# A change to a kernel

A Trainium2 kernel in Tile. Each change is traced through the code before it is run; then its result is given, and at the end why.

## The inputs

From the reference program:

~~~python
D_MODEL = 1024
BATCH = 1
SEQ = 256
DEPTH = 2
CONV_WIDTH = 512
CONV_A_K = 3
N_HEADS = 8
HEAD_DIM = 64
ATTN_WIDTH = N_HEADS * HEAD_DIM
ROT_DIM = HEAD_DIM // 4
ROPE_THETA = 500000.0
MOBA_BLOCK = 256
MOBA_TOPK = 3
Q_CHUNK = 64
LRU_WIDTH = 512
LRU_BLOCKS = 8
LRU_BLOCK_DIM = LRU_WIDTH // LRU_BLOCKS
CONV_C_K = 4
LRU_C = 8.0
N_BRANCHES = 3
IN_COLS = 3 * CONV_WIDTH + 3 * ATTN_WIDTH + 2 * LRU_WIDTH + N_BRANCHES * D_MODEL
D_FF = 2816
N_EXPERTS = 8
TOP_K = 2
EXPERT_FF = 3584
EPS = 1e-6
NEG = -1e30
kernel_name = "hybrid_gated_conv_moba_rglru_moe"
_drawn_inputs = setup_inputs
def setup_inputs(seed: int = 0) -> dict:
    key = jax.random.key(seed)
    ks = iter(jax.random.split(key, 32))
    L = DEPTH
    n_dense = (DEPTH + 1) // 2
    n_moe = DEPTH // 2
    def nrm(shape, fan_in):
        return jax.random.normal(next(ks), shape, jnp.float32) * (fan_in ** -0.5)
    def gain(shape):
        return 1.0 + 0.02 * jax.random.normal(next(ks), shape, jnp.float32)
    def bias(shape):
        return 0.02 * jax.random.normal(next(ks), shape, jnp.float32)
    a0 = jax.random.uniform(next(ks), (L, LRU_WIDTH), jnp.float32, 0.9, 0.999)
    return {
        "x": jax.random.normal(next(ks), (BATCH, SEQ, D_MODEL), jnp.float32),
        "norm_mix": gain((L, D_MODEL)),
        "w_in": nrm((L, D_MODEL, IN_COLS), D_MODEL),
        "conv_a_w": nrm((L, CONV_A_K, CONV_WIDTH), CONV_A_K),
        "wo_a": nrm((L, CONV_WIDTH, D_MODEL), CONV_WIDTH),
        "q_norm": gain((L, HEAD_DIM)),
        "k_norm": gain((L, HEAD_DIM)),
        "wo_b": nrm((L, ATTN_WIDTH, D_MODEL), ATTN_WIDTH),
        "conv_c_w": nrm((L, CONV_C_K, LRU_WIDTH), CONV_C_K),
        "conv_c_b": bias((L, LRU_WIDTH)),
        "rg_w_r": nrm((L, LRU_BLOCKS, LRU_BLOCK_DIM, LRU_BLOCK_DIM), LRU_BLOCK_DIM),
        "rg_b_r": bias((L, LRU_WIDTH)),
        "rg_w_i": nrm((L, LRU_BLOCKS, LRU_BLOCK_DIM, LRU_BLOCK_DIM), LRU_BLOCK_DIM),
        "rg_b_i": bias((L, LRU_WIDTH)),
        "rg_lambda": jnp.log(a0 / (1.0 - a0)),
        "wo_c": nrm((L, LRU_WIDTH, D_MODEL), LRU_WIDTH),
        "w_o": nrm((L, D_MODEL, D_MODEL), D_MODEL),
        "norm_ffn": gain((L, D_MODEL)),
        "ffn_w_gate": nrm((n_dense, D_MODEL, D_FF), D_MODEL),
        "ffn_w_up": nrm((n_dense, D_MODEL, D_FF), D_MODEL),
        "ffn_w_down": nrm((n_dense, D_FF, D_MODEL), D_FF),
        "moe_router": nrm((n_moe, D_MODEL, N_EXPERTS), D_MODEL),
        "moe_w_gate": nrm((n_moe, N_EXPERTS, D_MODEL, EXPERT_FF), D_MODEL),
        "moe_w_up": nrm((n_moe, N_EXPERTS, D_MODEL, EXPERT_FF), D_MODEL),
        "moe_w_down": nrm((n_moe, N_EXPERTS, EXPERT_FF, D_MODEL), EXPERT_FF),
    }
def setup_inputs(seed=0):
    import zlib
    import numpy as np
    out = dict(_drawn_inputs(seed))
    spreads = {}
    factors = {'q_norm': 4.356, 'k_norm': 6.474, 'rg_b_r': 8.0, 'rg_b_i': 6.767}
    for name, (base, spread) in spreads.items():
        noise = np.random.default_rng([zlib.crc32(name.encode()), seed]).standard_normal(out[name].shape)
        drawn = base * np.exp(spread * noise) if base else spread * noise
        out[name] = __import__('jax').numpy.asarray(drawn.astype(out[name].dtype))
    for name, factor in factors.items():
        out[name] = (out[name] * factor).astype(out[name].dtype)
    return out
~~~

## The kernel

This version passes the check below. Parts that the changes do not touch are left out, as marked.

~~~python
from collections import deque
import numpy as np
import concourse.bass as bass
import concourse.tile as tile
from concourse import mybir
from concourse._compat import with_exitstack
F32 = mybir.dt.float32
FR = mybir.dt.float32r
I32 = mybir.dt.int32
AF = mybir.ActivationFunctionType
OP = mybir.AluOpType
AX = mybir.AxisListType
PSUM = bass.MemoryType.PSUM
P = 128
D = 1024
KT = 8
S = 256
L = 2
NH = 8
NE = 8
F1 = 2816
FT1 = F1 // P
F2 = 3584
NC2 = F2 // 512
EPS = 1e-6
CAP = 128
RAWS = 6
AHEAD = 2
RATE = 1.75
K_ID, K_SUT, K_IOTA, K_MASK = 0, 128, 256, 384
K_COS = 640
K_SIN = 896
K_HSEL = 1152
K_TRI = 1154
K_N = 1218
Q_NM = 0
Q_NF = 16
Q_CA = 32
Q_CC = 56
Q_CB = 88
Q_BR = 96
Q_BI = 104
Q_LAM = 112
Q_QK = 120
Q_RT = 128
Q_N = 192
SWAP = list(range(8, 16)) + list(range(8)) + list(range(16, 32))
XA, BA, CA, QQ, KK, VV, XC, GC, GATE = range(9)
def _b(ap, pos, shape):
    return ap.unsqueeze(pos).to_broadcast(shape)
@with_exitstack
def trunk(ctx, tc, xt, cst, par, rgw, w_in, w_br, w_o, f_gu, f_d, m_g, m_u, m_d, out):
    nc = tc.nc
    dve, act, pe = nc.vector, nc.scalar, nc.tensor
    const = ctx.enter_context(tc.tile_pool(name="const", bufs=1))
    state = ctx.enter_context(tc.tile_pool(name="state", bufs=1))
    raws = ctx.enter_context(tc.tile_pool(name="raws", bufs=6))
    parts = ctx.enter_context(tc.tile_pool(name="parts", bufs=3))
    acts = ctx.enter_context(tc.tile_pool(name="acts", bufs=2))
    xT = state.tile([P, KT, S], F32, tag="xT", name="xT")
    par_t = const.tile([P, Q_N], F32, name="par_t")
    cst_t = const.tile([P, K_N], F32, name="cst_t")
    ones = const.tile([P, P], F32, name="ones")
# ... lines 64 to 68 left out
    ident = cst_t[:, K_ID:K_ID + P]
# ... lines 70 to 76 left out
    router = par_t[:, Q_RT:Q_RT + 64].rearrange("p (k e) -> p k e", k=KT)
    eps_t = const.tile([P, 1], F32, name="eps_t")
    dve.memset(eps_t, EPS)
    sp2 = const.tile([P, 8], F32, name="sp2")
    sp4 = const.tile([P, 8], F32, name="sp4")
    hb = const.tile([P, 16], F32, name="hb")
    def softplus_consts():
        lam = par_t[:, Q_LAM:Q_LAM + 8]
        dve.tensor_scalar(hb, par_t[:, Q_BR:Q_BR + 16], 0.5, None, OP.mult)
        t = [const.tile([P, 8], F32, name=f"spt{i}") for i in range(5)]
# ... lines 87 to 89 left out
        act.activation(e, a, AF.Exp, scale=-1.0)
# ... lines 91 to 104 left out
    U, H = 1024, 2048
    def load(raw, src, o, n, pieces=1):
        n = min(n - o, H)
        step = n // pieces
        for i in range(0, n, step):
            nc.sync.dma_start(raw[:, i:i + step], src[:, o + i:o + i + step])
        return raw
    def unit():
        return raws.tile([P, H], F32, tag="raw", name="raw")
    def tiles(src, n, new=unit, pieces=1):
        st = {}
        def get(i):
            o = i * U
            if o % H == 0:
                st["raw"] = load(new(), src, o, n, pieces)
            return split(st["raw"], o % H, min(U, n - o))
        return get
    def split(raw, o, n):
        hi = parts.tile([P, U], FR, tag="whi", name="whi")
        lo = parts.tile([P, U], FR, tag="wlo", name="wlo")
        r = raw[:, o:o + n]
        act.copy(hi[:, :n], r)
        dve.tensor_tensor(lo[:, :n], r, hi[:, :n].bitcast(F32), OP.subtract)
        return hi, lo
    def mm3(ps, wh, wl, at, xh, xl, first, last):
        n = len(xh)
        for k in range(n):
            w = wh[:, (at + k) * P:(at + k + 1) * P]
            pe.matmul(ps, w, xh[k], start=first and k == 0, stop=False)
            pe.matmul(ps, w, xl[k], start=False, stop=False)
        for k in range(n):
            pe.matmul(ps, wl[:, (at + k) * P:(at + k + 1) * P], xh[k], start=False, stop=last and k == n - 1)
    def split_act(hi, lo, src, scale=None):
        if scale is None:
            act.copy(hi, src)
            dve.tensor_tensor(lo, src, hi.bitcast(F32), OP.subtract)
        else:
            act.activation(hi, src, AF.Copy, scale=scale)
            dve.scalar_tensor_tensor(lo, src, scale, hi.bitcast(F32), OP.mult, OP.subtract)
    psums = []
    def bank(tag, bufs, name):
        return psums[-1].tile([P, 512], F32, tag=tag, bufs=bufs, name=name)
    def bank2(tag, bufs, name):
        return bank(tag, bufs, name).rearrange("p (a b) -> p a b", a=2)
    class Flow:
        def __init__(self):
            self.ahead = deque()
            self.queue = deque()
            self.lag = []
            self.rate, self.due = 1.0, 0.0
        def push(self, *fs):
            self.queue.extend(fs)
        def soon(self, *fs):
            self.lag.extend(fs)
        def settle(self):
            while self.lag:
                lag, self.lag = self.lag, []
                for f in lag:
                    f()
        def flush(self, n=None):
            while self.queue and (n is None or n > 0):
                self.queue.popleft()()
                n = None if n is None else n - 1
        def until(self, mark):
            while mark not in done:
                self.queue.popleft()()
        def step(self, prep, mm, fill=1):
            self.ahead.append((prep(), mm, fill))
            if len(self.ahead) > AHEAD:
                self.run()
        def run(self):
            w, mm, fill = self.ahead.popleft()
            lag, self.lag = self.lag, []
            mm(w)
            for f in lag:
                f()
            self.due = min(self.due + self.rate, 3.0)
            self.flush(int(self.due))
            self.due -= int(self.due)
        def end(self):
            while self.ahead:
                self.run()
    flow = Flow()
    done = set()
    def blocks(src, nk, xs, evac, pieces=1, fill=1):
        st = {}
        get = tiles(src, nk * 512, pieces=pieces)
        def mm(i):
            def f(w):
                xh, xl = ([x[:, k] for k in range(nk)] if not isinstance(x, list) else x for x in xs())
                hi, lo = w
                n = U // (nk * P)
                for b in range(n):
                    blk_ = i * n + b
                    if blk_ % 2 == 0:
                        st["ps"] = bank2("mm", 4, "ps_mm")
                    mm3(st["ps"][:, blk_ % 2], hi, lo, b * nk, xh, xl, True, True)
                    if blk_ % 2 == 1:
                        evac(blk_ // 2, st["ps"])
            return f
        for i in range(nk * 512 // U):
            flow.step(lambda i=i: get(i), mm(i), fill)
    class Norm:
        def __init__(self, col):
            self.g = par_t[:, col:col + KT]
            self.xh = acts.tile([P, KT, S], FR, tag="hh", name="xgh")
            self.xl = acts.tile([P, KT, S], FR, tag="hl", name="xgl")
            self.ps = bank("sm", 3, "ps_st")
        def pair(self, j):
            for k in (2 * j, 2 * j + 1):
                split_act(self.xh[:, k], self.xl[:, k], xT[:, k], self.g[:, k:k + 1])
            sq = acts.tile([P, 2, S], F32, tag="sq", bufs=2, name="sq")
            act.activation(sq, xT[:, 2 * j:2 * j + 2], AF.Square)
            def sums():
                for b in range(2):
                    pe.matmul(self.ps[:, :S], ones, sq[:, b], start=j + b == 0, stop=j == 3 and b == 1)
            flow.soon(sums)
        def finish(self):
            rstd = acts.tile([P, S], F32, tag="rstd", name="rstd")
            act.activation(rstd, self.ps[:, :S], AF.Sqrt, bias=eps_t, scale=1.0 / D)
            dve.reciprocal(rstd, rstd)
            self.rstd, self._rb = rstd, _b(rstd, 1, [P, 2, S])
        @property
        def rb(self):
            return self._rb
        def raw_parts(self):
            return self.xh, self.xl
        def parts(self):
            return self.hh, self.hl
        def normed(self):
            def one(j):
                def f():
                    if j == 0:
                        self.hh = acts.tile([P, KT, S], FR, tag="hh", name="nh")
                        self.hl = acts.tile([P, KT, S], FR, tag="hl", name="nl")
                    t = acts.tile([P, 2, S], F32, tag="sq", bufs=2, name="xr")
                    dve.tensor_tensor(t, xT[:, 2 * j:2 * j + 2], self.rb, OP.mult)
                    for b in range(2):
                        k = 2 * j + b
                        split_act(self.hh[:, k], self.hl[:, k], t[:, b], self.g[:, k:k + 1])
                return f
            return [one(j) for j in range(4)]
    class Norms:
        def __init__(self, col):
            self.col = col
        def pair(self, j):
            if j == 0:
                self.norm = Norm(self.col)
            self.norm.pair(j)
            if j == 3:
                flow.soon(self.norm.finish)
    def mixer(l, norm, mp):
        def t2(name, bufs=2, dt=F32):
            return mp.tile([P, 2, S], dt, tag=name, bufs=bufs, name=name)
        rg_t = mp.tile([P, 2, 4, P], F32, tag="rg", name="rg")
        act.dma_start(rg_t, rgw[l])
        late, lateA = [], []
        xcp = mp.tile([P, 4, S + 3], F32, tag="xcp", name="xcp")
# ... lines 263 to 267 left out
        def ev_xc(j, ps):
            act.copy(xcp[:, 2 * j:2 * j + 2, 3:S + 3], ps)
            def conv():
                for b in range(2):
                    f = 2 * j + b
                    o = xcv[j][:, b]
                    act.activation(o, xcp[:, f, 3:S + 3], AF.Identity, bias=ccb[:, f:f + 1], scale=ccw[:, 3, f:f + 1])
                    for k in range(3):
                        dve.scalar_tensor_tensor(o, xcp[:, f, k:k + S], ccw[:, k, f:f + 1], o, OP.mult, OP.add)
            late.append(conv)
        def ev_gc(j, ps):
            g = gl[j]
            act.copy(g, ps)
            def gelu():
                w = t2("gw", 1)
                act.activation(w, g, AF.Square, scale=0.044715 ** 0.5)
                dve.scalar_tensor_tensor(w, w, 1.0, g, OP.add, OP.mult)
                act.activation(w, w, AF.Tanh, scale=0.7978845608028654)
                dve.scalar_tensor_tensor(g, w, 1.0, g, OP.add, OP.mult)
            late.append(gelu)
        co = {}
        def recur(j):
            st = {}
            def gates():
                z = [bank2("sm", 3, "ps_z") for _ in range(2)]
                tr, ti = t2("l1", 1), t2("l2", 1)
                for i, t in ((0, tr), (1, ti)):
                    for b in range(2):
                        pe.matmul(z[i][:, b], rg_t[:, i, 2 * j + b], xcv[j][:, b], start=True, stop=True)
                    for b in range(2):
                        c = 8 * i + 4 * l + 2 * j + b
                        act.activation(t[:, b], z[i][:, b], AF.Tanh, bias=hb[:, c:c + 1], scale=0.5)
                st.update(tr=tr, ti=ti)
# ... lines 301 to 314 left out
            def scan():
                a, w, ti, tr = st["a"], st["w"], st["ti"], st["tr"]
                dve.tensor_tensor(ti, ti, w, OP.mult)
                for b in range(2):
                    dve.tensor_tensor_scan(tr[:, b], a[:, b], ti[:, b], 0.0, op0=OP.mult, op1=OP.add)
                dve.scalar_tensor_tensor(ti, gl[j], 0.25, tr, OP.mult, OP.mult)
                if j == 0:
                    co["h"] = mp.tile([P, 4, S], FR, tag="brh", bufs=2, name="ch")
                    co["l"] = mp.tile([P, 4, S], FR, tag="brl", bufs=2, name="cl")
                split_act(co["h"][:, 2 * j:2 * j + 2], co["l"][:, 2 * j:2 * j + 2], ti)
                if j == 1:
                    done.add(f"c{l}")
# ... lines 327 to 331 left out
        def ev_qk(i):
            gain = par_t[:, Q_QK + 4 * l + 2 * i:Q_QK + 4 * l + 2 * i + 2]
            def ev(j, ps):
                sh = t2("gt", 3)
                sq = t2("gt", 3)
                r = mp.tile([P, 2, S], F32, tag=f"qk{i}{j}", name=f"qk{i}{j}")
                act.activation(sq, ps, AF.Square)
                dve.stream_shuffle(sh, ps, SWAP)
                dve.scalar_tensor_tensor(r, ps, gain[:, 0:1], _b(cosT, 1, [P, 2, S]), OP.mult, OP.mult)
                def sums():
                    for b in range(2):
                        for tt in range(2):
                            f = 2 * j + b
                            pe.matmul(ps_s[:, i, tt, 2 * f:2 * f + 2], sq[:, b, tt * P:tt * P + P], hsel, start=True, stop=True)
# ... lines 346 to 350 left out
        rqk = mp.tile([P, 2, 2, 8], F32, tag="rqk", name="rqk")
        rq = rqk[:, 0]
        def qk_stats():
            act.activation(rqk, ps_s, AF.Sqrt, bias=eps_t)
            dve.reciprocal(rqk, rqk)
            kx = mp.tile([P, 2, 8, 64], F32, tag="xcp", name="kx")
            for t in range(2):
                act.copy(kx[:, t], _b(rqk[:, 1, t], 2, [P, 8, 64]))
            cv["kx"] = kx
        def k_scale(j):
            def f():
                pk = bank2("sm", 3, "ps_k")
                for b in range(2):
                    f_ = 2 * j + b
                    for t in range(2):
                        w = cv["kx"][:, t, 2 * f_:2 * f_ + 2].rearrange("p h d -> p (h d)")
                        pe.matmul(pk[:, b, t * P:t * P + P], w, ident, start=True, stop=True)
                dve.tensor_tensor(qk[1][j], qk[1][j], pk, OP.mult)
            return f
        v = mp.tile([P, 2, 512], F32, tag="v", name="v")
        def values():
            st = {}
            get = tiles(w_in[l, VV], 4096)
            def mm(i):
                def f(w):
                    hi, lo = w
                    if i == 0:
                        st["ps"] = [bank("mm", 4, "ps_v") for _ in range(2)]
                    hh, hl = norm.raw_parts()
                    for t in range(2):
                        ts = slice(t * P, t * P + P)
                        for xs, w in ((hh, hi), (hl, hi), (hh, lo)):
                            for k in (2 * i, 2 * i + 1):
                                o = (k % 2) * 512
                                pe.matmul(st["ps"][t], xs[:, k, ts], w[:, o:o + 512], start=k == 0 and w is hi and xs is hh,
                                          stop=k == KT - 1 and w is lo)
                    if i == 3:
                        ps, rt = bank("sm", 3, "ps_t"), mp.tile([P, 2], F32, tag="rt", name="rt")
                        for t in range(2):
                            pe.matmul(ps[:, t:t + 1], norm.rstd[:, t * P:t * P + P], ident[:, 0:1], start=True, stop=True)
                        dve.tensor_copy(rt, ps[:, 0:2])
                        for t in range(2):
                            act.activation(v[:, t], st["ps"][t], AF.Copy, scale=rt[:, t:t + 1])
# ... lines 394 to 396 left out
        def ev_xa(j, ps):
            if j == 0:
                cv["xa"] = [t2("xa") for _ in range(2)]
                cv["ua"] = mp.tile([P, 4, S + 2], F32, tag="ua", name="ua")
                nc.gpsimd.memset(cv["ua"][:, :, 0:2], 0.0)
                cv["ah"] = mp.tile([P, 4, S], FR, tag="brh", bufs=2, name="ah")
                cv["al"] = mp.tile([P, 4, S], FR, tag="brl", bufs=2, name="al")
            dve.tensor_tensor(cv["xa"][j], ps, norm.rb, OP.mult)
# ... lines 405 to 408 left out
            def conv():
                for b in range(2):
                    f = 2 * j + b
                    o = xa[j][:, b]
                    act.activation(o, ua[:, f, 2:S + 2], AF.Copy, scale=caw[:, 2, f:f + 1])
                    for k in range(2):
                        dve.scalar_tensor_tensor(o, ua[:, f, k:k + S], caw[:, k, f:f + 1], o, OP.mult, OP.add)
            def out():
                dve.tensor_tensor(xa[j], xa[j], cv["ba", j], OP.mult)
                split_act(cv["ah"][:, 2 * j:2 * j + 2], cv["al"][:, 2 * j:2 * j + 2], xa[j])
                if j == 1:
                    done.add(f"a{l}")
            lateA.extend([conv, out])
        def ev_ba(j, ps):
            cv["ba", j] = t2(f"l{j + 1}", 1)
            dve.tensor_tensor(cv["ba", j], ps, norm.rb, OP.mult)
        bo = {}
        def head(h):
# ... lines 427 to 429 left out
            def scores():
# ... lines 431 to 434 left out
                sm = mp.tile([P, 384], F32, tag="sm", bufs=2, name="sm")
                mx = mp.tile([P, 6], F32, tag="mx", bufs=4, name="mx")
# ... lines 437 to 448 left out
            def turn():
                pt = bank("sm", 3, "ps_pt")
                for i in range(3):
                    pe.transpose(pt[:, i * P:i * P + P], st["sm"][:, i * P:i * P + P], ident)
                st["pT"] = mp.tile([P, 384], F32, tag="pT", bufs=2, name="pT")
                act.copy(st["pT"], pt[:, 0:384])
            def values():
# ... lines 456 to 462 left out
                if h == 0:
                    bo["h"] = mp.tile([P, 4, S], FR, tag="brh", bufs=2, name="bh")
                    bo["l"] = mp.tile([P, 4, S], FR, tag="brl", bufs=2, name="bl")
# ... lines 466 to 470 left out
        mg = mp.tile([P, KT, S], F32, tag="mg", name="mg")
        mo = {}
        def branch(i, n, ys, mark=None):
            sig = {}
            for hf in range(2):
                def ev_g(j, ps):
                    t = t2("gt", 3)
                    act.activation(t, ps, AF.Tanh, scale=0.5)
                    sig[j] = t
                def ev_y(j, ps, hf=hf):
                    q = 4 * hf + 2 * j
                    m = mg[:, q:q + 2]
                    if n == 0:
                        dve.scalar_tensor_tensor(m, sig[j], 1.0, ps, OP.add, OP.mult)
                    else:
                        dve.scalar_tensor_tensor(sig[j], sig[j], 1.0, ps, OP.add, OP.mult)
                        dve.tensor_tensor(m, m, sig[j], OP.add)
                    if n == 2:
                        if q == 0:
                            mo["h"] = acts.tile([P, KT, S], FR, tag="hh", name="mh")
                            mo["l"] = acts.tile([P, KT, S], FR, tag="hl", name="ml")
                        split_act(mo["h"][:, q:q + 2], mo["l"][:, q:q + 2], m, 0.5)
                blocks(w_in[l, GATE + 2 * i + hf], KT, norm.parts, ev_g)
                if mark is not None:
                    flow.until(mark)
                blocks(w_br[l, i, hf], 4, ys, ev_y)
# ... lines 497 to 505 left out
        blocks(w_in[l, CA], KT, norm.parts, ev_ca)
        flow.push(qk_stats, k_scale(0), k_scale(1))
        hs = [head(h) for h in range(NH)]
        hq = [hs[h - i][i] for h in range(NH + 2) for i in range(3) if 0 <= h - i < NH]
        flow.push(*hq[:3])
        flow.rate = RATE
        blocks(w_in[l, XC], KT, norm.parts, ev_xc)
        flow.push(*lateA)
        blocks(w_in[l, GC], KT, norm.parts, ev_gc)
        flow.push(*hq[3:15])
        lq = [lambda i=i: late[i]() for i in range(4)] + recur(0) + recur(1)
        for i in range(9):
            flow.push(hq[15 + i])
            if i % 2 == 0:
                flow.push(lq[i // 2])
        flow.push(*lq[5:])
        branch(0, 0, lambda: (cv["ah"], cv["al"]), f"a{l}")
        branch(1, 1, lambda: (bo["h"], bo["l"]), f"b{l}")
        flow.rate = 1.0
        branch(2, 2, lambda: (co["h"], co["l"]), f"c{l}")
        flow.end()
        return lambda: (mo["h"], mo["l"])
    def mix_out(l, ms, after):
        for hf in range(2):
            def ev_o(j, ps, hf=hf):
                q = 4 * hf + 2 * j
                dve.tensor_tensor(xT[:, q:q + 2], xT[:, q:q + 2], ps, OP.add)
                after(q // 2)
            blocks(w_o[l, hf], KT, ms, ev_o)
        flow.end()
    def ffn(norm, after, fp):
        th = fp.tile([P, FT1, S], FR, name="th")
        tl = fp.tile([P, FT1, S], FR, name="tl")
        flow.push(*norm.normed())
        hold = {}
        def ev(c, late):
            def f(j, ps):
                if j == 0:
                    s = fp.tile([P, 2, S], F32, tag="s", bufs=2, name="s")
                    if not late:
                        dve.tensor_tensor(s, ps, norm.rb, OP.mult)
                        act.activation(s, s, AF.Silu)
                    else:
                        act.activation(s, ps, AF.Silu)
                    hold["s"] = s
                else:
                    s = hold["s"]
                    if not late:
                        dve.tensor_tensor(s, s, norm.rb, OP.mult)
                    dve.tensor_tensor(s, s, ps, OP.mult)
                    split_act(th[:, 2 * c:2 * c + 2], tl[:, 2 * c:2 * c + 2], s)
            return f
        for c in range(F1 // 256):
            late = c > 1
            blocks(f_gu[c], KT, norm.parts if late else norm.raw_parts, ev(c, late))
        for m in range(KT):
            st = {}
            get = tiles(f_d[m], FT1 * P)
            def mm(i, m=m, st=st):
                def f(w):
                    hi, lo = w
                    if i == 0:
                        st["ps"] = bank("mm", 4, "ps_d")
                    o, n = 8 * i, min(8, FT1 - 8 * i)
                    mm3(st["ps"][:, :S], hi, lo, 0, [th[:, o + k] for k in range(n)], [tl[:, o + k] for k in range(n)],
                        i == 0, i == 2)
                    if i == 2:
                        dve.tensor_tensor(xT[:, m], xT[:, m], st["ps"][:, :S], OP.add)
                        if m % 2 == 1:
                            after(m // 2)
                return f
            for i in range(3):
                flow.step(lambda i=i, get=get: get(i), mm(i))
        flow.end()
    class Moe:
        def __init__(self, ep):
            self.ep = ep
            self.n_raw = 0
            self.g = par_t[:, Q_NF + 8:Q_NF + 16]
        def tile(self, shape, name, dt=F32, bufs=1, tag=None):
            return self.ep.tile(shape, dt, tag=tag or name, bufs=bufs, name=name)
        def pair(self, j):
            if j == 0:
                self.xg = self.tile([P, KT, S], "xg", tag="acc")
                self.h2h = acts.tile([P, 2, D], FR, tag="hh", name="h2h")
                self.h2l = acts.tile([P, 2, D], FR, tag="hl", name="h2l")
                self.ps_l = [bank("sm", 3, "ps_l") for _ in range(2)]
                self.ps_v = [bank(t, b, "ps_v") for t, b in (("sm", 3), ("at", 1))]
            sq = acts.tile([P, 2, S], F32, tag="sq", bufs=2, name="sq")
            act.activation(sq, xT[:, 2 * j:2 * j + 2], AF.Square)
            for k in (2 * j, 2 * j + 1):
                dve.tensor_scalar(self.xg[:, k], xT[:, k], self.g[:, k:k + 1], None, OP.mult)
            def sums():
                for b in range(2):
                    k = 2 * j + b
                    for t in range(2):
                        ts = slice(t * P, t * P + P)
                        pe.matmul(self.ps_l[t][:, 0:8], self.xg[:, k, ts], router[:, k], start=k == 0, stop=k == KT - 1)
                if j == 3:
                    self.logits()
                for b in range(2):
                    k = 2 * j + b
                    for t in range(2):
                        ts = slice(t * P, t * P + P)
                        pe.matmul(self.ps_v[t][:, 0:1], sq[:, b, ts], ones[:, 0:1], start=k == 0, stop=k == KT - 1)
            def turn():
                ps = bank2("mm", 4, "ps_tr")
                for t in range(2):
                    for b in range(2):
                        pe.transpose(ps[:, t, b * P:b * P + P], self.xg[:, 2 * j + b, t * P:t * P + P], ident)
                c = slice(256 * j, 256 * j + 256)
                split_act(self.h2h[:, :, c], self.h2l[:, :, c], ps)
            flow.soon(sums, turn)
        def logits(self):
            self.lg = self.tile([P, 2, 8], "lg")
            for t in range(2):
                dve.tensor_copy(self.lg[:, t], self.ps_l[t][:, 0:8])
        def route(self):
            T = self.tile
            lg, self.rt = self.lg, T([P, 2], "rt")
            sq, sel = acts.tile([P, 2, S], F32, tag="sq", bufs=2, name="gt"), T([P, 2, 8], "sel")
            gt, eq = (sq[:, i, 0:128].rearrange("p (t a b) -> p t a b", t=2, a=8) for i in range(2))
            la, lb = _b(lg, 2, [P, 2, 8, 8]), _b(lg, 3, [P, 2, 8, 8])
            dve.tensor_tensor(gt, la, lb, OP.is_gt)
            dve.tensor_tensor(eq, la, lb, OP.is_equal)
            dve.tensor_tensor(eq, eq, _b(tri, 1, [P, 2, 8, 8]), OP.mult)
            dve.tensor_tensor(gt, gt, eq, OP.add)
            dve.tensor_reduce(sel, gt, AX.X, OP.add)
            dve.tensor_scalar(sel, sel, 1.5, None, OP.is_lt)
            ps_r = bank("sm", 3, "ps_r")
            pe.matmul(ps_r[:, 0:8], sut, sel[:, 0], start=True, stop=True)
            pe.matmul(ps_r[:, 8:16], sut, sel[:, 1], start=True, stop=False)
            pe.matmul(ps_r[:, 8:16], ones, sel[:, 0], start=False, stop=True)
            self.rk = T([P, 2, 8], "rk")
            dve.scalar_tensor_tensor(self.rk, ps_r[:, 0:16].rearrange("p (t e) -> p t e", t=2), 1.0, sel, OP.add, OP.mult)
            self.oh0 = self.places(0, self.rk)
            pe.matmul(ps_r[:, 16:24], ones, sel[:, 0], start=True, stop=False)
            pe.matmul(ps_r[:, 16:24], ones, sel[:, 1], start=False, stop=True)
            self.cmax = T([P, 1], "cmax")
            dve.tensor_reduce(self.cmax, ps_r[:, 16:24], AX.X, OP.max)
            for t in range(2):
                dve.tensor_copy(self.rt[:, t:t + 1], self.ps_v[t][:, 0:1])
            self.sel = sel
        def weigh(self):
            T = self.tile
            lg, sel, rt = self.lg, self.sel, self.rt
            act.activation(rt, rt, AF.Sqrt, bias=eps_t, scale=1.0 / D)
            dve.reciprocal(rt, rt)
            self.cint = T([P, 1], "cint", I32)
            dve.tensor_copy(self.cint, self.cmax)
            cf, m1 = T([P, 2, 8], "cf"), T([P, 2], "m1")
            dve.tensor_tensor(lg, lg, _b(rt, 2, [P, 2, 8]), OP.mult)
            dve.tensor_reduce(m1, lg, AX.X, OP.max)
            dve.tensor_tensor(cf, lg, _b(m1, 2, [P, 2, 8]), OP.subtract)
            act.activation(cf, cf, AF.Exp)
            dve.tensor_tensor(cf, cf, sel, OP.mult)
            dve.tensor_reduce(m1, cf, AX.X, OP.add)
            dve.reciprocal(m1, m1)
            self.rc = T([P, 2, 8, 2], "rc")
            dve.tensor_copy(self.rc[:, :, :, 0], _b(rt, 2, [P, 2, 8]))
            dve.tensor_tensor(self.rc[:, :, :, 1], cf, _b(m1, 2, [P, 2, 8]), OP.mult)
        def start_acc(self):
            self.acc = self.tile([P, 2, D], "acc")
            for t in range(2):
                for q in range(2):
                    ps = bank("mm", 4, "ps_tr")
                    for i in range(4):
                        pe.transpose(ps[:, i * P:i * P + P], xT[:, 4 * q + i, t * P:t * P + P], ident)
                    act.copy(self.acc[:, t, 512 * q:512 * q + 512], ps)
        def places(self, p, rk):
            oh = self.tile([P, 2, 2, P], "oh", FR)
            for t in range(2):
                for e in range(2):
                    dve.tensor_scalar(oh[:, t, e], iota, rk[:, t, 2 * p + e:2 * p + e + 1], None, OP.is_equal)
            return oh
        def gather(self, p, oh, tag, bufs):
            if p % 2 == 0:
                xh = acts.tile([P, KT, 2, P], FR, tag="hh", name="xh")
                xl = acts.tile([P, KT, 2, P], FR, tag="hl", name="xl")
            else:
                xh = self.tile([P, KT, 2, P], "xh", FR)
                xl = self.tile([P, KT, 2, P], "xl", FR)
            fs = []
            for f in range(KT):
                def one(f=f):
                    ps = bank2(tag, bufs, "ps_x")
                    for i, src in ((0, self.h2h), (1, self.h2l)):
                        for t in range(2):
                            pe.matmul(ps[:, i], src[:, t, f * P:f * P + P], oh[:, t].rearrange("p e s -> p (e s)"),
                                      start=t == 0, stop=t == 1)
                    act.copy(xh[:, f].rearrange("p e s -> p (e s)"), ps[:, 0])
                    dve.tensor_copy(xl[:, f].rearrange("p e s -> p (e s)"), ps[:, 1])
                fs.append(one)
            return xh, xl, fs
        def slots(self, p, oh):
            ps = bank("sm", 2, "ps_rs")
            for e in range(2):
                for t in range(2):
                    pe.matmul(ps[:, 2 * e:2 * e + 2], oh[:, t, e].bitcast(F32), self.rc[:, t, 2 * p + e], start=t == 0, stop=t == 1)
            rs = self.tile([P, 2, 2], "rs", bufs=2)
            dve.tensor_copy(rs, ps[:, 0:4].rearrange("p (e i) -> p e i", e=2))
            return rs
        def back(self, e, oh):
            ps = bank("sm", 2, "ps_c")
            for t in range(2):
                pe.transpose(ps[:, t * P:t * P + P], oh[:, t, e % 2].bitcast(F32), ident)
            ct = acts.tile([P, S], FR, tag="rstd", name="ct")
            act.copy(ct, ps[:, 0:S])
            return ct
        def unit(self):
            r = self.n_raw % (6 + RAWS)
            self.n_raw += 1
            if 2 <= r < 2 + RAWS:
                return self.ep.tile([P, H], F32, tag="raw", bufs=RAWS, name="raw")
            return unit()
        def experts(self, rk, first):
            st = {}
            rk = rk or (lambda: self.rk)
            def gate_up(e, c, i, later=False):
                src = (m_g, m_u)[i]
                hold = {}
                get = tiles(src[e, c], 4096, self.unit)
                def mm(n):
                    def f(w):
                        hi, lo = w
                        xh, xl = st["x", e // 2][:2]
                        if n == 0:
                            hold["ps"] = bank("gu", 4, "ps_gu")
                        ps = hold["ps"]
                        for xs, w in ((xh, hi), (xl, hi), (xh, lo)):
                            for k in (2 * n, 2 * n + 1):
                                o = (k % 2) * 512
                                pe.matmul(ps, xs[:, k, e % 2], w[:, o:o + 512], start=k == 0 and w is hi and xs is xh,
                                          stop=k == KT - 1 and w is lo)
                        if n == 3:
                            rs = st["rs", e // 2][:, e % 2, 0:1]
                            if i == 0:
                                s = acts.tile([P, 512], F32, tag="sq", bufs=2, name="s")
                                act.activation(s, ps, AF.Silu, scale=rs)
                                st["s", e, c] = s
                            else:
                                s = st["s", e, c]
                                dve.scalar_tensor_tensor(s, ps, rs, s, OP.mult, OP.mult)
                    return f
                fs = [lambda n=n: flow.step(lambda: get(n), mm(n)) for n in range(4)]
                if later:
                    return fs
                for f in fs:
                    f()
            def turn(e, c):
                s = st["s", e, c]
                ps = bank("sm", 2, "ps_tt")
                for i in range(4):
                    pe.transpose(ps[:, i * P:i * P + P], s[:, i * P:i * P + P], ident)
                th = self.tile([P, 512], "th", FR, bufs=2)
                tl = self.tile([P, 512], "tl", FR, bufs=2)
                split_act(th, tl, ps)
                st["t", e, c] = th, tl
            def down(e, c):
                get = tiles(m_d[e, c], 4096, self.unit)
                def mm(n):
                    def f(w):
                        hi, lo = w
                        if c == 0 and n == 0:
                            st["y", e] = [bank("y", 2, "ps_y") for _ in range(2)]
                        th, tl = st["t", e, c]
                        ts = slice(n * P, n * P + P)
                        a, z = c == 0 and n == 0, c == NC2 - 1 and n == 3
                        for t_, w in ((th, hi), (tl, hi), (th, lo)):
                            for q in range(2):
                                os, y = slice(q * 512, q * 512 + 512), st["y", e][q]
                                pe.matmul(y, t_[:, ts], w[:, os], start=a and w is hi and t_ is th, stop=z and w is lo)
                        if c == NC2 - 1 and n == 3:
                            y = state.tile([P, 2, D], FR, tag="xT", name="y")
                            for q in range(2):
                                os = slice(q * 512, q * 512 + 512)
                                split_act(y[:, 0, os], y[:, 1, os], st["y", e][q], st["rs", e // 2][:, e % 2, 1:2])
                            st["ys", e] = y
                            flow.push(*[combine(e, q, t) for q in range(2) for t in range(2)])
                    return f
                for n in range(4):
                    flow.step(lambda n=n: get(n), mm(n))
            def combine(e, q, t):
                def f():
                    ps = bank("sm", 2, "ps_cb")
                    for i in range(2):
                        pe.matmul(ps, st["ct", e][:, t * P:t * P + P], st["ys", e][:, i, q * 512:q * 512 + 512],
                                  start=i == 0, stop=i == 1)
                    a = self.acc[:, t, q * 512:q * 512 + 512]
                    dve.tensor_tensor(a, a, ps, OP.add)
                return f
            def begin(p, oh=None, tag="sm", bufs=2):
                def f():
                    o = self.places(p, rk()) if oh is None else oh
                    xh, xl, fs = self.gather(p, o, tag, bufs)
                    st["x", p] = xh, xl
                    flow.queue.extendleft(reversed(fs + [lambda: st.update({("rs", p): self.slots(p, o), ("oh", p): o})]))
                return f
            seq = [(e, c) for e in range(NE) for c in range(NC2)]
            def start():
                if first:
                    begin(0, self.oh0, "gu", 4)()
                    flow.flush(KT)
                    self.weigh()
                    flow.flush()
                else:
                    begin(0)()
                    flow.flush()
            def rest():
                for n, (e, c) in enumerate(seq):
                    if n:
                        gate_up(e, c, 0)
                        turn(*seq[n - 1])
                    else:
                        for i in range(AHEAD, 4):
                            head[i]()
                    gate_up(e, c, 1)
                    if n:
                        down(*seq[n - 1])
                    if c == 2:
                        flow.push(lambda e=e: st.update({("ct", e): self.back(e, st["oh", e // 2])}))
                    if c == 3 and e % 2 == 1 and e + 1 < NE:
                        flow.push(begin(e // 2 + 1))
                turn(*seq[-1])
                down(*seq[-1])
                flow.end()
                flow.flush()
            head = gate_up(0, 0, 0, True)
            for i in range(AHEAD):
                head[i]()
            return start, rest
    with tc.tile_pool(name="psA", bufs=1, space=PSUM) as ps:
        psums.append(ps)
        norm = Norm(Q_NM)
        for j in range(4):
            norm.pair(j)
            flow.settle()
        norm.finish()
        with tc.tile_pool(name="mix0", bufs=1) as pool:
            ms = mixer(0, norm, pool)
        nxt = Norms(Q_NF)
        mix_out(0, ms, nxt.pair)
        norm = nxt.norm
        nxt = Norms(Q_NM + 8)
        with tc.tile_pool(name="ffn", bufs=1) as pool:
            ffn(norm, nxt.pair, pool)
        with tc.tile_pool(name="mix1", bufs=1) as pool:
            ms = mixer(1, nxt.norm, pool)
        ep = ctx.enter_context(tc.tile_pool(name="moe", bufs=1))
        m = Moe(ep)
        mix_out(1, ms, m.pair)
        flow.settle()
        flow.flush()
        start, rest = m.experts(None, True)
        m.route()
        m.start_acc()
    with tc.tile_pool(name="psB", bufs=1, space=PSUM) as ps:
        psums.append(ps)
        start()
        rest()
        def store():
            for t in range(2):
                for q in range(2):
                    c = slice(512 * q, 512 * q + 512)
                    nc.sync.dma_start(out[t * P:t * P + P, c], m.acc[:, t, c])
        store()
        rk2 = m.tile([P, 2, 8], "rk2")
        dve.tensor_scalar(rk2, m.rk, float(-CAP), None, OP.add)
        most = nc.values_load(m.cint[0:1, 0:1], min_val=0, max_val=S)
        with tc.If(most > CAP):
            start, rest = m.experts(lambda: rk2, False)
            start()
            rest()
            store()
def _consts():
# ... lines 881 to 900 left out
def _feat(a, n):
    a = np.asarray(a)
    a = a.reshape(a.shape[:-1] + (n, P))
    return np.moveaxis(a, -1, 0).reshape(P, -1)
def _layout(i):
# ... lines 906 to 909 left out
    for l in range(L):
        for g in (i["q_norm"][l], i["k_norm"][l]):
            qk += [np.tile(g, 2), np.tile(g[partner], 2)]
# ... lines 913 to 921 left out
    def cols(w, width):
        k, n = w.shape[-2:]
        w = w.reshape(w.shape[:-2] + (k // P, P, n // width, width))
        m = w.ndim
        return w.transpose(tuple(range(m - 4)) + (m - 2, m - 3, m - 4, m - 1))
    def fixed(w):
        c = cols(w, P)
        s = c.shape
        c = c.reshape(s[:-4] + (s[-4] // 4, 4) + s[-3:])
        c = np.moveaxis(c, -4, -3)
        return c.reshape(c.shape[:-3] + (-1,))
# ... lines 933 to 944 left out
def kernel(**inputs):
    import concourse.bacc as bacc
    from concourse.bass_utils import run_bass_kernel_spmd
    arrays = {f"in_{k}": v for k, v in _layout(inputs).items()}
    nc = bacc.Bacc("TRN2", target_bir_lowering=False, num_devices=1)
    args = [nc.dram_tensor(k, a.shape, mybir.dt.from_np(a.dtype), kind="ExternalInput").ap() for k, a in arrays.items()]
    args.append(nc.dram_tensor("out_0_dram", (S, D), F32, kind="ExternalOutput").ap())
    with tile.TileContext(nc) as tc:
        trunk(tc, *args)
    r = run_bass_kernel_spmd(nc, [arrays], core_ids=[0])
    return r.results[0]["out_0_dram"].reshape(1, S, D)
~~~

## The check

Each version is built for the chip and then run in the instruction-level simulator with its race detector on. The run must end, and the outputs must be finite and agree with the reference within bounds. A version can fail by a data race, a semaphore race, a deadlock, NaN or inf, wrong values, a read of memory that it has not written, or a refusal by the build. The simulator fills memory that was never written with NaN and refuses most reads of bytes that still belong to an earlier tile. Tile gives a tile its slot at its first write; tiles of one tag take their slots in the order in which the code first writes them, while other ready work may be reordered; a deadlock over slots is found when the kernel is built.

## Change 1, to the kernel above

~~~diff
--- before.py
+++ after.py
@@ -27,6 +27,7 @@
 RAWS = 6
 AHEAD = 2
 RATE = 1.75
+TURN = 5
 K_ID, K_SUT, K_IOTA, K_MASK = 0, 128, 256, 384
 K_COS = 640
 K_SIN = 896
@@ -813,13 +814,11 @@
                     flow.flush()
             def rest():
                 for n, (e, c) in enumerate(seq):
-                    if n:
-                        gate_up(e, c, 0)
-                        turn(*seq[n - 1])
-                    else:
-                        for i in range(AHEAD, 4):
-                            head[i]()
-                    gate_up(e, c, 1)
+                    todo = (gate_up(e, c, 0, True) if n else head[AHEAD:]) + gate_up(e, c, 1, True)
+                    for i, f in enumerate(todo):
+                        f()
+                        if n and i == TURN:
+                            turn(*seq[n - 1])
                     if n:
                         down(*seq[n - 1])
                     if c == 2:
@@ -834,6 +833,11 @@
             for i in range(AHEAD):
                 head[i]()
             return start, rest
+    import contextlib
+    CFG={'mix': 'P'}
+    def MAN(n):
+        e={getattr(mybir.EngineType,{'P':'PE','D':'DVE','A':'Activation'}[x]) for x in CFG.get(n,'')}
+        return tc.manual_schedule(engines=e) if e else contextlib.nullcontext()
     with tc.tile_pool(name="psA", bufs=1, space=PSUM) as ps:
         psums.append(ps)
         norm = Norm(Q_NM)
@@ -841,19 +845,19 @@
             norm.pair(j)
             flow.settle()
         norm.finish()
-        with tc.tile_pool(name="mix0", bufs=1) as pool:
+        with MAN("mix"), tc.tile_pool(name="mix0", bufs=1) as pool:
             ms = mixer(0, norm, pool)
         nxt = Norms(Q_NF)
-        mix_out(0, ms, nxt.pair)
+        with MAN('out'): mix_out(0, ms, nxt.pair)
         norm = nxt.norm
         nxt = Norms(Q_NM + 8)
-        with tc.tile_pool(name="ffn", bufs=1) as pool:
+        with MAN("ffn"), tc.tile_pool(name="ffn", bufs=1) as pool:
             ffn(norm, nxt.pair, pool)
-        with tc.tile_pool(name="mix1", bufs=1) as pool:
+        with MAN("mix"), tc.tile_pool(name="mix1", bufs=1) as pool:
             ms = mixer(1, nxt.norm, pool)
         ep = ctx.enter_context(tc.tile_pool(name="moe", bufs=1))
         m = Moe(ep)
-        mix_out(1, ms, m.pair)
+        with MAN('out'): mix_out(1, ms, m.pair)
         flow.settle()
         flow.flush()
         start, rest = m.experts(None, True)
@@ -862,7 +866,8 @@
     with tc.tile_pool(name="psB", bufs=1, space=PSUM) as ps:
         psums.append(ps)
         start()
-        rest()
+        with tc.manual_schedule(engines={mybir.EngineType.PE,mybir.EngineType.DVE,mybir.EngineType.Activation}):
+            rest()
         def store():
             for t in range(2):
                 for q in range(2):
~~~

### Trace

1. The diff, hunk by hunk.
 - `TURN = 5` is a new constant.
 - `rest()` puts the four gate steps and four up steps in one list and calls `turn(*seq[n - 1])` after index 5, where it used to follow index 3. It touches `s` (tag `sq`, 2 bufs), `th`/`tl` (2 each), PSUM `sm` (2), `gu` (4) and `y` (2).
 - `CFG`/`MAN` select engines for `tc.manual_schedule`. Only `'mix'` is set, to PE; `'out'` and `'ffn'` get a null context.
 - Both mixers run with PE scheduled manually.
 - The first `rest()` runs with PE, DVE and Activation manual. The one inside `tc.If` stays free.

2. Python validity of the new `rest()`. `gate_up(e, c, 0, True)` returns a list, and so does `head[AHEAD:]`. In `lambda n=n: flow.step(lambda: get(n), mm(n))` each entry binds its own n. Building the up list early allocates nothing, since `unit` runs inside `get`. At n=0, `head[2]` and `head[3]` are followed by u0..u3, as before. This is sound.

3. Is `s` ready at `turn`, and is its slot safe? `step` runs the matmul two steps behind. At trip n=1, g1 runs u3 of trip 0, so `st["s",0,0]` is finished. Index 5 (u1) runs g3 of trip 1, which writes the new `s`, and only then does `turn` read the old one. Two `s` tiles are live against `bufs=2`. The write of s(2) needs s(0) released, and turn(0) came a whole trip earlier. A middle trip adds four `down` steps before g0, which only lengthens the distance. The last trip ends in `turn(*seq[-1])` with u3 possibly still pending: before it come u2, u3 and then `down(*seq[n - 1])` with four steps, so d1 has already run u3. The closing line is that `down` call.

4. Does `down` find its `th`? d0's matmul of trip n-1 runs when d2 is stepped, after u3. `turn` at index 5 precedes it. th(n-1) needs th(n-3), whose `down` matmuls ended at g1 of trip n-1. Two buffers suffice.

5. What does manual order demand in `rest`? Taking it as program order on the named engines, a tile's first write on such an engine must not wait for a read placed later on it.
 - `whi`/`wlo`: step i writes, then matmul i-2 reads. Tiles i, i-1 and i-2 fill three buffers, and i-3 has been read.
 - `gu`: a bank is written at n==0 and read at n==3; at most two are live.
 - `y` banks: `down(e,0)` n==0 follows the `split_act` of e-1.
 - SBUF `y` (tag `xT`, 1 buf): four `combine` calls drain at one per run, and the next `y` is about 84 runs away.
 - `oh`: `back` for odd e is pushed at c==2, `begin` at c==3, and the queue is FIFO.
 - `sm`: every user reads its bank within its own function.
 No backward wait appears here.

6. The mixers with PE in program order. The same demand applies indirectly: a PE instruction may wait for another engine, whose write waits for a slot, whose release waits for a PE instruction placed later. Candidates are tags shared across phases.
 - `brh`/`brl` (2 bufs, three users ah, bh, ch): `ch` needs `ah` released. The queue holds 12 head items, then the interleave. Branch 0 has 12 runs at 1.75, about 21 items, which reaches about `lq[2]`. `scan(0)` comes later, so the reads of `ah` precede it.
 - `gt`: two `sig` tiles against three buffers are in order.
 - `l1`/`l2`: `ba` is consumed by `out` in `lateA`, before `gates`.
 - `mm`: each evacuation follows its own blocks.

7. Tag `xcp` has one buffer and two users: `xcp = mp.tile([P, 4, S + 3], ..., tag="xcp")` and `kx = mp.tile([P, 2, 8, 64], ..., tag="xcp")`. Which is written first? `conv` reads `xcp[:, f, k:k + S]` from column 0, while `ev_xc`, printed whole, writes only `3:S + 3`. Columns 0:3 must be filled elsewhere. Lines 263 to 267, directly after the tile, are the natural place but are left out. No printed line after the push of `qk_stats` fills them. The likely order is padding first, `kx` second, so `kx` waits for the release of `xcp`, meaning after both `conv` functions.

8. Where do these sit on PE? `flow.push(qk_stats, k_scale(0), k_scale(1))` follows `blocks(w_in[l, CA], ...)`, with two CA steps still ahead. The first XC step runs CA2 and pops one item. The second runs CA3 and pops about two more at 1.75. With an empty backlog, the PE stream is CA2, CA3, the matmuls of `k_scale`, then XC0 to XC3. A backlog of several items would be needed to push `k_scale` past XC3, which runs on the sixth of these steps.

9. Does that close a cycle? `k_scale` has `pe.matmul(pk..., w, ident, ...)` with w taken from `cv["kx"]`. `kx` is written by `act.copy(kx[:, t], ...)`, which needs the slot. The slot needs the reads in `conv`, and `conv` needs `act.copy(xcp[...], ps)` of both halves, hence XC0 to XC3. Under free scheduling, PE may run the XC blocks first: they use `mm` banks and do not need `kx`, so the earlier version completes. With PE held in program order, XC0 waits behind `k_scale`, which waits for `conv`, which waits for XC3. Nothing on ACT or DVE can break this.

10. Correction to the certainty of step 7: if the omitted code filled the padding from a queued function after `qk_stats`, `kx` would take the slot first. `k_scale` would then release it before `ev_xc`, and PE order would be harmless. No printed line supports that. The Trainium skill does not say how `manual_schedule` orders slots.

11. Other failures: no new operand or dtype appears, no space grows, and semaphores are still generated. PSUM bank pairs keep their tracked dependencies. Wrong values or NaN have no source in the diff.

12. Weighing. The moved `turn` and the manual `rest` trace cleanly. The fault met first is in `mix0`: PE program order puts `k_scale` ahead of the XC matmuls needed to free the `xcp` slot for `kx`. It would show as a slot deadlock at build. The reservation is the unseen padding write and the queue backlog. The forecast is a deadlock.

Verdict before the run: it deadlocks (chance of passing: 42 in 100).

### Result

The version deadlocked.

~~~text
DeadlockException: Deadlock detected!
Tile kx_944 (needed by I-945, InstTensorCopy from kernel.py::359) is waiting for a slot of tag 'xcp' of pool 'mix0' (bufs=1); all of that tag's slots are held by xcp_134.
Tile whi_1045 (needed by I-1047, InstTensorCopy from kernel.py::127) is waiting for a slot of tag 'whi' (without tag= or offset=, a tile's tag is its name) of pool 'parts' (bufs=3); all of that tag's slots are held by whi_913, whi_947, whi_990.
Tile raw_1485 (needed by I-1486, InstDMACopy from kernel.py::111) is waiting for a slot of tag 'raw' (without tag= or offset=, a tile's tag is its name) of pool 'raws' (bufs=6); all of that tag's slots are held by raw_1080, raw_1155, raw_1218, raw_1303, raw_1401, raw_988.
If the tiles on a line above must be live at the same time, raise bufs= for their tag or give some of them another tag.
  line 957, in kernel: with tile.TileContext(nc) as tc:
~~~

## Trying a fix

Steps 7 to 9 found this fault: `kx_944` waits for the one `xcp` slot of pool `mix0`, held by `xcp_134`, under PE program order. A repair can give `kx` another slot; that of `mg` is first written later and costs no space.

~~~diff
--- before.py
+++ after.py
@@ -355,5 +355,5 @@
             act.activation(rqk, ps_s, AF.Sqrt, bias=eps_t)
             dve.reciprocal(rqk, rqk)
-            kx = mp.tile([P, 2, 8, 64], F32, tag="xcp", name="kx")
+            kx = mp.tile([P, 2, 8, 64], F32, tag="mg", name="kx")
             for t in range(2):
                 act.copy(kx[:, t], _b(rqk[:, 1, t], 2, [P, 8, 64]))
~~~

`kx` takes 4096 bytes per partition inside the 8192 of `mg`, so no pool grows. `k_scale(1)` reads it last, and `flow.until(mark)` in branch 0 drains the queue past that item before `ev_y` first writes `mg`. PE then meets no wait on `conv` at `k_scale`. The remaining risk is a second backward wait in the left-out lines or in the manual `rest()`; the printed tags trace in order, so a pass is likely. Chance of passing: 83 in 100.

The patched version passed the check.

The patched version passed, with the moved `turn` and all manual scheduling kept, so the patch cures the fault; it was not run on a chip. The forecast says that `flow.until(mark)` "drains the queue past that item"; by step 8's count `k_scale(1)` is popped already in the second XC step. It ties the first write of `mg` to the last read of `kx`. A tag of its own for `kx` would avoid that tie, but its 4096 bytes per partition do not fit beside the other tiles of the pool and the pools already open.

## Why change 1 failed

The rule is that, on an engine held to written order, no instruction may depend on a tile whose slot is released only after work placed later on that same engine. That a slot is given at first write comes from the text of the check; that a manual engine keeps written order is a reading that the runs fit. The shared tag stood in the first kernel too: free PE order protected it, since XC matmuls could overtake `k_scale`.

On a chip. The build stops while the instructions are being ordered, so no program exists and nothing reaches a chip.

The trace in hindsight. No number that decided the case needs changing: steps 7 to 9 hold, and so does the recount of step 8. At rate 1.75 the first two XC steps pop 1 and then 2 items, which are `qk_stats`, `k_scale(0)` and `k_scale(1)`.

Step 7 rested on left-out lines for the padding write. The message settles who holds the slot, and so closes step 10's doubt for this case. Step 8 assumed an empty queue; the order of the tile numbers in the message fits that, likely.

The moved `turn` and the manual `rest()` of steps 2 to 5 stand in the patched version, which passed with PE manual in both mixers as well. No run tested any of them alone.

To carry over. When an engine is switched from free to written order, list each tag whose slots serve different tiles in that region. Check that no instruction waiting for the later tile stands on that engine ahead of the work that lets the earlier tile be released.
